# Rework of the end of the expert loop: position of the overflow branch, the last block's activation, the final combine and the output norm

A Trainium2 kernel in Tile, reviewed for correctness before it was run.

## The reference

~~~python
import jax, jax.numpy as jnp
from jax import lax
import numpy as np
D_MODEL = 1024
BATCH = 1
SEQ = 512
DEPTH = 1
N_MEM = 256
EPS = 1e-6
MLSTM_HEADS = 4
MLSTM_HEAD_DIM = D_MODEL // MLSTM_HEADS
MLSTM_DIM = MLSTM_HEADS * MLSTM_HEAD_DIM
MLSTM_CHUNK = 128
CONV_WIDTH = 4
SGU_GROUPS = 8
SGU_GROUP_DIM = D_MODEL // SGU_GROUPS
SGU_DIM = SGU_GROUPS * SGU_GROUP_DIM
SGU_CHUNK = 128
N_BRANCH = 2
IN_WIDTHS = (2 * MLSTM_DIM, MLSTM_DIM, MLSTM_DIM, MLSTM_HEADS, MLSTM_HEADS, SGU_DIM, SGU_DIM, N_BRANCH * D_MODEL)
IN_DIM = sum(IN_WIDTHS)
SPLIT_POINTS = tuple(int(s) for s in np.cumsum(IN_WIDTHS)[:-1])
XATTN_HEADS = 4
XATTN_HEAD_DIM = D_MODEL // XATTN_HEADS
XATTN_DIM = XATTN_HEADS * XATTN_HEAD_DIM
MOE_GROUPS = 4
EXPERTS_PER_GROUP = 8
N_EXPERTS = MOE_GROUPS * EXPERTS_PER_GROUP
MOE_TOPK = 2
EXPERT_FF = D_MODEL // 2
MOE_BLOCK = 128
kernel_name = 'hybrid_mlstm_sgu_xattn_hmoe'
def rmsnorm(x, g):
    x32 = x.astype(jnp.float32)
    y = x32 * lax.rsqrt(jnp.mean(x32 * x32, axis=-1, keepdims=True) + EPS)
    return (y * g.astype(jnp.float32)).astype(x.dtype)
def causal_depthwise_conv(x, w, b):
    c = x.shape[-1]
    y = lax.conv_general_dilated(x, w[:, None, :].astype(x.dtype), window_strides=(1,),
                                 padding=[(CONV_WIDTH - 1, 0)],
                                 dimension_numbers=('NWC', 'WIO', 'NWC'),
                                 feature_group_count=c)
    return y + b.astype(x.dtype)
def mlstm_chunkwise(q, k, v, i_pre, f_pre):
    B, S, H, dh = q.shape
    L = MLSTM_CHUNK
    nc = S // L
    f32 = jnp.float32
    def to_chunks(a):
        return a.astype(f32).reshape(B, nc, L, H, dh).transpose(1, 0, 3, 2, 4)
    qc = to_chunks(q)
    kc = to_chunks(k) * (dh ** -0.5)
    vc = to_chunks(v)
    logf = jax.nn.log_sigmoid(f_pre.astype(f32)).reshape(B, nc, L, H).transpose(1, 0, 3, 2)
    ig = i_pre.astype(f32).reshape(B, nc, L, H).transpose(1, 0, 3, 2)
    causal = jnp.tril(jnp.ones((L, L), dtype=bool))
    def step(carry, inp):
        C, n, m = carry
        q_, k_, v_, lf, ic = inp
        b = jnp.cumsum(lf, axis=-1)
        dmat = jnp.where(causal, b[..., :, None] - b[..., None, :] + ic[..., None, :], -jnp.inf)
        inter = b + m[..., None]
        m_t = jnp.maximum(inter, jnp.max(dmat, axis=-1))
        dexp = jnp.exp(dmat - m_t[..., None])
        inter_w = jnp.exp(inter - m_t)
        s = jnp.einsum('bhtd,bhsd->bhts', q_, k_) * dexp
        num = jnp.einsum('bhts,bhsd->bhtd', s, v_) + inter_w[..., None] * jnp.einsum('bhtd,bhde->bhte', q_, C)
        den = jnp.sum(s, axis=-1) + inter_w * jnp.einsum('bhtd,bhd->bht', q_, n)
        h = num / jnp.maximum(jnp.abs(den), jnp.exp(-m_t))[..., None]
        b_last = b[..., -1]
        w_log = b_last[..., None] - b + ic
        m_new = jnp.maximum(b_last + m, jnp.max(w_log, axis=-1))
        decay = jnp.exp(b_last + m - m_new)
        ws = jnp.exp(w_log - m_new[..., None])
        C_new = decay[..., None, None] * C + jnp.einsum('bhs,bhsd,bhse->bhde', ws, k_, v_)
        n_new = decay[..., None] * n + jnp.einsum('bhs,bhsd->bhd', ws, k_)
        return (C_new, n_new, m_new), h
    init = (jnp.zeros((B, H, dh, dh), f32), jnp.zeros((B, H, dh), f32), jnp.zeros((B, H), f32))
    _, hs = lax.scan(step, init, (qc, kc, vc, logf, ig))
    return hs.transpose(1, 0, 3, 2, 4).reshape(B, S, H, dh).astype(q.dtype)
def spatial_gating(u, v, sgu_norm_g, w_s, b_s):
    B, S, _ = u.shape
    nc = S // SGU_CHUNK
    u = jax.nn.gelu(u)
    v = rmsnorm(jax.nn.gelu(v), sgu_norm_g)
    vb = v.reshape(B, nc, SGU_CHUNK, SGU_GROUPS, SGU_GROUP_DIM)
    w_causal = jnp.tril(w_s).astype(v.dtype)
    mixed = jnp.einsum('gts,bcsgd->bctgd', w_causal, vb) + b_s.T.astype(v.dtype)[:, :, None]
    return u * mixed.reshape(B, S, SGU_DIM)
def hybrid_mixer(xn, w_in, b_gate, b_if, conv_w, conv_b, mh_norm_g, sgu_norm_g, w_s, b_s, w_out):
    B, S, _ = xn.shape
    proj = xn @ w_in
    qk, v, o, i_pre, f_pre, u, sv, gates = jnp.split(proj, SPLIT_POINTS, axis=-1)
    qk = jax.nn.silu(causal_depthwise_conv(qk, conv_w, conv_b))
    q, k = jnp.split(qk, 2, axis=-1)
    b_i, b_f = jnp.split(b_if, 2)
    hd = (B, S, MLSTM_HEADS, MLSTM_HEAD_DIM)
    h = mlstm_chunkwise(q.reshape(hd), k.reshape(hd), v.reshape(hd), i_pre + b_i, f_pre + b_f)
    y_a = rmsnorm(h, mh_norm_g.reshape(MLSTM_HEADS, MLSTM_HEAD_DIM)).reshape(B, S, MLSTM_DIM) * jax.nn.sigmoid(o)
    y_b = spatial_gating(u, sv, sgu_norm_g, w_s, b_s)
    g_a, g_b = jnp.split(jax.nn.sigmoid(gates + b_gate), 2, axis=-1)
    return (g_a * y_a + g_b * y_b) @ w_out
def memory_cross_attention(xn, mn, w_xq, w_xkv, w_xo):
    B, S, _ = xn.shape
    M = mn.shape[1]
    q = (xn @ w_xq).reshape(B, S, XATTN_HEADS, XATTN_HEAD_DIM)
    k, v = jnp.split(mn @ w_xkv, 2, axis=-1)
    k = k.reshape(B, M, XATTN_HEADS, XATTN_HEAD_DIM)
    v = v.reshape(B, M, XATTN_HEADS, XATTN_HEAD_DIM)
    scores = jnp.einsum('bshd,bmhd->bhsm', q, k).astype(jnp.float32) * (XATTN_HEAD_DIM ** -0.5)
    p = jax.nn.softmax(scores, axis=-1).astype(v.dtype)
    out = jnp.einsum('bhsm,bmhd->bshd', p, v).reshape(B, S, XATTN_DIM)
    return out @ w_xo
def hierarchical_moe(xn, w_rg, b_rg, w_re, b_re, w1, w3, w2):
    B, S, D = xn.shape
    N = B * S
    xt = xn.reshape(N, D)
    g_logits = (xt @ w_rg + b_rg).astype(jnp.float32)
    g_idx = jnp.argmax(g_logits, axis=-1)
    p_g = jnp.take_along_axis(jax.nn.softmax(g_logits, axis=-1), g_idx[:, None], axis=1)
    e_logits = (xt @ w_re + b_re).astype(jnp.float32).reshape(N, MOE_GROUPS, EXPERTS_PER_GROUP)
    e_in_group = jnp.take_along_axis(e_logits, g_idx[:, None, None], axis=1)[:, 0]
    top_v, top_i = lax.top_k(e_in_group, MOE_TOPK)
    gate = p_g * jax.nn.softmax(top_v, axis=-1)
    expert = g_idx[:, None].astype(jnp.int32) * EXPERTS_PER_GROUP + top_i.astype(jnp.int32)
    A = N * MOE_TOPK
    e_flat = expert.reshape(A)
    tok_flat = jnp.repeat(jnp.arange(N, dtype=jnp.int32), MOE_TOPK)
    order = jnp.argsort(e_flat)
    e_sorted = e_flat[order]
    counts = jnp.bincount(e_flat, length=N_EXPERTS)
    starts = jnp.cumsum(counts) - counts
    padded = (counts + MOE_BLOCK - 1) // MOE_BLOCK * MOE_BLOCK
    pends = jnp.cumsum(padded)
    pstarts = pends - padded
    dest_sorted = (pstarts[e_sorted] + jnp.arange(A, dtype=jnp.int32) - starts[e_sorted]).astype(jnp.int32)
    n_blocks = -(-A // MOE_BLOCK) + N_EXPERTS
    P = n_blocks * MOE_BLOCK
    buf_tok = jnp.zeros((P,), jnp.int32).at[dest_sorted].set(tok_flat[order])
    block_expert = jnp.minimum(
        jnp.searchsorted(pends, jnp.arange(n_blocks, dtype=jnp.int32) * MOE_BLOCK, side='right'),
        N_EXPERTS - 1).astype(jnp.int32)
    def block_ffn(args):
        tok, e = args
        xb = xt[tok]
        hb = jax.nn.silu(xb @ w1[e]) * (xb @ w3[e])
        return hb @ w2[e]
    out_buf = lax.map(block_ffn, (buf_tok.reshape(n_blocks, MOE_BLOCK), block_expert)).reshape(P, D)
    dest = jnp.zeros((A,), jnp.int32).at[order].set(dest_sorted)
    y_assign = out_buf[dest].reshape(N, MOE_TOPK, D)
    y = jnp.einsum('nk,nkd->nd', gate.astype(xt.dtype), y_assign)
    return y.reshape(B, S, D)
def setup_inputs(seed: int = 0) -> dict:
    key = jax.random.key(seed)
    ks = jax.random.split(key, 32)
    D, L = D_MODEL, DEPTH
    def nrm(k, shape, scale):
        return jax.random.normal(k, shape, jnp.float32) * scale
    def gain(k, shape):
        return 1.0 + 0.02 * jax.random.normal(k, shape, jnp.float32)
    b_i = nrm(ks[4], (L, MLSTM_HEADS), 0.1)
    b_f = jnp.linspace(3.0, 6.0, MLSTM_HEADS, dtype=jnp.float32)[None, :] + nrm(ks[5], (L, MLSTM_HEADS), 0.1)
    return {
        'x': nrm(ks[0], (BATCH, SEQ, D), 1.0),
        'mem': nrm(ks[1], (BATCH, N_MEM, D), 1.0),
        'norm_mix_g': gain(ks[2], (L, D)),
        'w_in': nrm(ks[3], (L, D, IN_DIM), D ** -0.5),
        'b_gate': nrm(ks[6], (L, N_BRANCH * D), 0.02),
        'b_if': jnp.concatenate([b_i, b_f], axis=-1),
        'conv_w': nrm(ks[7], (L, CONV_WIDTH, 2 * MLSTM_DIM), CONV_WIDTH ** -0.5),
        'conv_b': nrm(ks[8], (L, 2 * MLSTM_DIM), 0.02),
        'mh_norm_g': gain(ks[9], (L, MLSTM_DIM)),
        'sgu_norm_g': gain(ks[10], (L, SGU_DIM)),
        'w_s': nrm(ks[11], (L, SGU_GROUPS, SGU_CHUNK, SGU_CHUNK), SGU_CHUNK ** -0.5),
        'b_s': gain(ks[12], (L, SGU_GROUPS, SGU_CHUNK)),
        'w_out': nrm(ks[13], (L, D, D), D ** -0.5),
        'norm_x_g': gain(ks[14], (L, D)),
        'norm_mem_g': gain(ks[15], (L, D)),
        'w_xq': nrm(ks[16], (L, D, XATTN_DIM), D ** -0.5),
        'w_xkv': nrm(ks[17], (L, D, 2 * XATTN_DIM), D ** -0.5),
        'w_xo': nrm(ks[18], (L, XATTN_DIM, D), XATTN_DIM ** -0.5),
        'norm_moe_g': gain(ks[19], (L, D)),
        'w_rg': nrm(ks[20], (L, D, MOE_GROUPS), D ** -0.5),
        'b_rg': nrm(ks[21], (L, MOE_GROUPS), 0.01),
        'w_re': nrm(ks[22], (L, D, N_EXPERTS), D ** -0.5),
        'b_re': nrm(ks[23], (L, N_EXPERTS), 0.01),
        'w1': nrm(ks[24], (L, N_EXPERTS, D, EXPERT_FF), D ** -0.5),
        'w3': nrm(ks[25], (L, N_EXPERTS, D, EXPERT_FF), D ** -0.5),
        'w2': nrm(ks[26], (L, N_EXPERTS, EXPERT_FF, D), EXPERT_FF ** -0.5),
        'norm_f_g': gain(ks[27], (D,)),
    }
def reference(x, mem, norm_mix_g, w_in, b_gate, b_if, conv_w, conv_b, mh_norm_g, sgu_norm_g, w_s, b_s, w_out,
              norm_x_g, norm_mem_g, w_xq, w_xkv, w_xo, norm_moe_g, w_rg, b_rg, w_re, b_re, w1, w3, w2, norm_f_g):
    for l in range(DEPTH):
        x = x + hybrid_mixer(rmsnorm(x, norm_mix_g[l]), w_in[l], b_gate[l], b_if[l], conv_w[l], conv_b[l],
                             mh_norm_g[l], sgu_norm_g[l], w_s[l], b_s[l], w_out[l])
        x = x + memory_cross_attention(rmsnorm(x, norm_x_g[l]), rmsnorm(mem, norm_mem_g[l]),
                                       w_xq[l], w_xkv[l], w_xo[l])
        x = x + hierarchical_moe(rmsnorm(x, norm_moe_g[l]), w_rg[l], b_rg[l], w_re[l], b_re[l],
                                 w1[l], w3[l], w2[l])
    return rmsnorm(x, norm_f_g)
_drawn_inputs = setup_inputs
def setup_inputs(seed=0):
    import zlib
    import numpy as np
    out = dict(_drawn_inputs(seed))
    spreads = {}
    factors = {'norm_mix_g': 2.834,
     'b_gate': 8.0,
     'conv_b': 30.15,
     'mh_norm_g': 11.865,
     'sgu_norm_g': 5.347,
     'b_s': 5.262,
     'norm_x_g': 8.0,
     'norm_mem_g': 8.0,
     'b_rg': 64.0,
     'b_re': 44.352,
     'norm_f_g': 9.71,
     'norm_moe_g': 8.0,
     'w_rg': 3.081,
     'w_re': 3.091,
     'w1': 2.882,
     'w3': 2.7,
     'w2': 2.694}
    for name, (base, spread) in spreads.items():
        noise = np.random.default_rng([zlib.crc32(name.encode()), seed]).standard_normal(out[name].shape)
        drawn = base * np.exp(spread * noise) if base else spread * noise
        out[name] = __import__('jax').numpy.asarray(drawn.astype(out[name].dtype))
    for name, factor in factors.items():
        out[name] = (out[name] * factor).astype(out[name].dtype)
    return out
~~~

## The kernel before

This version passed the check below.

Parts that the change does not touch are left out, as marked.

~~~python
from collections import deque
from contextlib import ExitStack
import numpy as np
import concourse.bass as bass
import concourse.tile as tile
from concourse import mybir
from concourse._compat import with_exitstack
import concourse._compat as _compat
def _warn_once_fixed(msg, *args, **kwargs):
    pass
_compat.warn_once_per_call_stack = _warn_once_fixed
_compat.log.warn_once_per_call_stack = _warn_once_fixed
try:
    import concourse.bass as _b
    _b.log.warn_once_per_call_stack = _warn_once_fixed
except Exception:
    pass
F32 = mybir.dt.float32
F32R = mybir.dt.float32r
BF = mybir.dt.bfloat16
I32 = mybir.dt.int32
AF = mybir.ActivationFunctionType
OP = mybir.AluOpType
AX = mybir.AxisListType
P = 128
D = 1024
S = 512
T = S // P
NMEM = 256
TM = NMEM // P
H = 4
DH = 256
EPS = 1e-6
NE = 32
FF = 512
CAP = 64
BIG = 1e30
SLOT = 2048
NSLOT = 19
POS = 16
NBLK = NE + 2
DYN = 4
@with_exitstack
def trunk(ctx: ExitStack, tc: tile.TileContext, a: dict, out: bass.AP, dbg=None):
    nc = tc.nc
    PE, DV, AC, PO = nc.tensor, nc.vector, nc.scalar, nc.gpsimd
    cst = ctx.enter_context(tc.tile_pool(name="cst", bufs=1))
    big = ctx.enter_context(tc.tile_pool(name="big", bufs=1))
    psp = ctx.enter_context(tc.tile_pool(name="psp", bufs=1, space=bass.MemoryType.PSUM))
    drm = ctx.enter_context(tc.tile_pool(name="drm", bufs=1, space=bass.MemoryType.DRAM))
    ctx.enter_context(tc.manual_schedule())
    def dump(name, ap):
        if dbg is not None and name in dbg:
            nc.sync.dma_start(dbg[name], ap)
    def view(pool, shape, dt, name, tag, bufs, width):
        free = shape[1:]
        n = int(np.prod(free))
        t = pool.tile([P, n], dt, name=name, tag=tag, bufs=bufs, padded_shape=[P, width])[0:shape[0]]
# ... lines 59 to 62 left out
        return t
    def slot(shape, dt=F32, name="m8"):
        return view(big, shape, dt, name, "m8", NSLOT, SLOT * (2 if dt == BF else 1))
    def k4(shape, dt=F32, name="k4"):
# ... lines 67 to 71 left out
    def md(shape, dt=F32, name="md"):
        return view(big, shape, dt, name, "md", 5, T * NBLK * (2 if dt == BF else 1))
    def bank(shape, dt=F32, name="ps"):
        return view(psp, shape, dt, name, "ps", 8, 512)
    def warm(a_, b_, n, ps=None):
        if ps is None:
            ps = bank([P, 512], name="wu")
# ... lines 79 to 83 left out
    x_sb = cst.tile([P, T, D], F32, name="x_sb")
# ... lines 85 to 88 left out
    def bcast(v, n, tl):
        nc.gpsimd.dma_start(tl, bass.AP(tensor=v.tensor, offset=v.offset, ap=[[0, P], [1, n]]))
    def gain(name, src, eng=None):
        g = k4([P, D], name=name)
        (eng or nc.gpsimd).dma_start(g, bass.AP(tensor=src.tensor, offset=src.offset, ap=[[0, P], [1, D]]))
        return g
    g_mix = gain("g_mix", a["norm_mix_g"], nc.scalar)
    ident = cst.tile([P, P], F32, name="ident")
# ... lines 97 to 99 left out
    mhalf = cst.tile([P, 16], F32, name="mhalf")
# ... lines 101 to 179 left out
    def rstd_of(ssq, n, width, r=None):
# ... lines 181 to 185 left out
        return r
    def rstd_tok(src, dst):
        ssq = sm([P, 1], name="ssq")
        AC.activation(dst, src, AF.Square, accum_out=ssq)
        return rstd_of(ssq, 1, D)
    def norm_tok(src, g, dst, r=None):
        if r is None:
            r = rstd_tok(src, dst)
        DV.scalar_tensor_tensor(dst, src, r, g, op0=OP.mult, op1=OP.mult)
    def transposed(src, hi, lo, t):
        ps = bank([P, 4, P], name="pT")
        for k in range(4):
# ... lines 198 to 204 left out
    def turn(xs, parts, t):
        for i in range(2):
            transposed(xs[:, i * 512:(i + 1) * 512], parts[0][i], parts[1][i], t)
    def norms(n, src, g, parts):
        xs = {}
        for t in range(n + 2):
# ... lines 211 to 215 left out
            yield
    def three(ps, lh, ll, rh, rl, first, last):
        PE.matmul(ps, lh, rh, start=first, stop=False)
        PE.matmul(ps, ll, rh, start=False, stop=False)
        PE.matmul(ps, lh, rl, start=False, stop=last)
    def tok_unit(ps, parts, kh, w, t, first, last, mid=None):
        hi, lo = w
        ts = slice(t * P, (t + 1) * P)
# ... lines 224 to 280 left out
    vec = cst.tile([P, 96], F32, name="vec")
    wif = cst.tile([P, 8, 8], F32, name="wif")
    nc.sync.dma_start(wif, w_in[:, I0:I0 + 8].rearrange("(k p) c -> p k c", p=P))
    bif = cst.tile([64, 1], F32, name="bif")
# ... lines 285 to 337 left out
    def if_block():
# ... lines 339 to 347 left out
        for k in range(8):
            xh, xl = xn[0][k // 4][:, k % 4], xn[1][k // 4][:, k % 4]
            PE.matmul(ps[0:36], wh[:, k], xh, start=k == 0, stop=False)
            PE.matmul(ps[0:36], wh[:, k], xl, start=False, stop=False)
            PE.matmul(ps[0:36], wl[:, k], xh, start=False, stop=k == 7)
        gi = k2([4, S], name="gi")
        DV.tensor_scalar(gi, ps[0:4], bif[0:4], None, op0=OP.add)
# ... lines 355 to 363 left out
        AC.copy(lf, f)
        mxt = slot([36, 2, 512], F32R, name="mxt")
        sel, mx2 = mxt[:, 0].rearrange("p (h q) -> p h q", q=P), mxt[:, 1]
        sel_ = k2([36, 4, P], name="sel_")
# ... lines 368 to 374 left out
        for j in range(T):
            js = slice(j * P, (j + 1) * P)
            DV.tensor_tensor_scan(b[:, js], ones_r, lf[:, js], 0.0, op0=OP.mult, op1=OP.add)
        ap = gi
        DV.tensor_sub(ap, ap, b)
        mx = k2([4, S], name="mx")
        mt = lf
        for j in range(T):
            js = slice(j * P, (j + 1) * P)
            ini = 0.0 if j == 0 else mt[:, j * P - 1:j * P]
            DV.tensor_tensor_scan(mx[:, js], ap[:, js], ap[:, js], ini, op0=OP.max, op1=OP.max)
            DV.tensor_add(mt[:, js], b[:, js], mx[:, js])
        yield
# ... lines 388 to 390 left out
        for i in range(T):
            cur = ap[:, i * P:(i + 1) * P]
            srcs[i, i] = cur
            for j in range(i + 1, T):
# ... lines 395 to 398 left out
        for _ in range(5):
            yield
        pc = bank([P, 14, 4], name="pcol")
        for n, kk in enumerate(sorted(srcs)):
            PE.transpose(pc[:, n], srcs[kk], ident[0:4, 0:4])
        for j in range(T):
            PE.transpose(pc[:, 10 + j], mt[:, j * P:(j + 1) * P], ident[0:4, 0:4])
        cols = cst.tile([P, 14, 4], F32, name="cols")
        AC.copy(cols[:, 0:10], pc[:, 0:10])
        AC.activation(cols[:, 10:14], pc[:, 10:14], AF.Exp, scale=-1.0)
        idx = {kk: n for n, kk in enumerate(sorted(srcs))}
        AC.copy(mx2[0:4], mx)
# ... lines 411 to 413 left out
    def mlstm(hb):
        cols, idx, sel, mx2 = gates["g"]
        hns = slot([P, T, 512], name="ya")
        ya[hb] = hns
        stl = slot([P, 10 * P], F32R, name="stl")
        for hh in range(2):
            h = 2 * hb + hh
            q, k = qk[0, hb], qk[1, hb]
            mb = bank([P, S], name="mb")
            PE.matmul(mb, sel[:, h], mx2, start=True, stop=True)
            st, at = {}, 0
            for i in range(T):
                n = (T - i) * P
                ps = bank([P, S], name="sc")[:, 0:n]
                for c in range(2):
                    three(ps, *(x[:, 2 * hh + c, i * P:(i + 1) * P] for x in k),
# ... lines 430 to 433 left out
                for j in range(i, T):
                    AC.activation(de[:, (j - i) * P:(j - i + 1) * P],
                                  dg if j == i else mb[:, j * P:(j + 1) * P], AF.Exp, scale=-1.0,
                                  bias=cols[:, idx[i, j], h:h + 1])
                de = de[:, 0:n]
# ... lines 439 to 450 left out
            for j in range(T):
                ps = bank([P, S], name="pv")
                for i in range(j + 1):
                    sh, sl_ = (x[:, (j - i) * P:(j - i + 1) * P] for x in st[i])
                    PE.matmul(ps[:, 0:DH + 2], sh, vt[h][:, i], start=i == 0, stop=False)
                    PE.matmul(ps[:, 0:DH], sh, vl[hb][:, i, hh], start=False, stop=False)
                    PE.matmul(ps[:, 0:DH + 2], sl_, vt[h][:, i], start=False, stop=i == j)
                if behind:
                    rs = rstd_of(behind[1], 1, DH)
# ... lines 460 to 474 left out
    def o_block(hb):
        og[hb] = slot([P, T, 512], name="og")
        def evac(t, ps):
            AC.activation(og[hb][:, t], ps, AF.Sigmoid)
# ... lines 479 to 493 left out
    def sgu_prep():
        wsn = slot([P, 8, P], name="wsn")
        nc.gpsimd.dma_start(wsn, a["w_s"][0].rearrange("g t s -> t g s"))
        PO.affine_select(wsn, wsn, pattern=[[0, 8], [-1, P]], base=0, channel_multiplier=1,
                         compare_op=OP.is_ge, fill=0.0)
        sgw["t"] = [slot([P, 8, P], F32R, name=n) for n in ("wsTh", "wsTl")]
        for _ in range(4):
            yield
        for i in range(2):
            ps = bank([P, 4, P], name="pws")
            for k in range(4):
                PE.transpose(ps[:, k], wsn[:, 4 * i + k], ident)
            hi, lo = (x[:, 4 * i:4 * i + 4] for x in sgw["t"])
            AC.copy(hi, ps)
            DV.tensor_sub(lo, ps, hi.bitcast(F32))
            yield
    for hb in range(2):
        v_block(hb)
        if hb == 0:
            pv_ = bank([P, 96], name="pvec")
            PE.transpose(pv_, vrow, ident[0:96, 0:96])
            AC.copy(vec, pv_)
            g_mh = gain("g_mh", a["mh_norm_g"])
            side.append(if_block())
        qk_block(hb, 0)
# ... lines 519 to 526 left out
        side.append(gated(hb))
    g_sgu = gain("g_sgu", a["sgu_norm_g"])
    sv = {}
    svq = cst.tile([P, 2, T], F32, name="svq")
    def sv_block(hb):
        sv[hb] = slot([P, T, 512], name="sv")
        def evac(t, ps):
            AC.activation(sv[hb][:, t], ps, AF.Gelu_apprx_tanh)
# ... lines 535 to 544 left out
    def sv_parts(hb):
        raw, sv[hb] = sv[hb], [slot([P, T, 512], F32R, name=n) for n in ("svh", "svl")]
        for t in range(T):
            DV.scalar_tensor_tensor(raw[:, t], raw[:, t], svr[:, t:t + 1],
# ... lines 549 to 553 left out
    def u_block(hb):
        ub[hb] = slot([P, T, 512], name="ub")
        def evac(t, ps):
            AC.activation(ub[hb][:, t], ps, AF.Gelu_apprx_tanh)
        block_tok(xn, evac)
    def mix(hb):
        for gl in range(4):
            g = hb * 4 + gl
            gs = slice(gl * P, (gl + 1) * P)
            ps = bank([P, T, P], name="mixp")
            three(ps, *(x[:, g] for x in sgw["t"]), *(x[:, :, gs] for x in sv[hb]), True, True)
            DV.scalar_tensor_tensor(ub[hb][:, :, gs], ps, vec[:, 80 + g:81 + g], ub[hb][:, :, gs],
                                    op0=OP.add, op1=OP.mult)
            yield
    yT = ([], [])
    def turn_y(hb):
        for i in range(2):
            yT[i].append(slot([P, 4, S], F32R, name=f"y{'hl'[i]}"))
        for t in range(T):
            transposed(ya[hb][:, t], yT[0][hb], yT[1][hb], t)
# ... lines 574 to 585 left out
    def half_tok(parts, kh, c, pumps=1):
        w = nxt()
        ahead()
        for t in range(T):
            ps = bank([P, 512], name="acc")
            tok_unit(ps, parts, kh, w, t, True, True)
            xs = x_sb[:, t, c * 512:(c + 1) * 512]
            DV.tensor_add(xs, xs, ps)
            pump(pumps)
    g_mem = gain("g_mem", a["norm_mem_g"])
    memT = (slot([P, 8, NMEM], F32R, name="memh"), slot([P, 8, NMEM], F32R, name="meml"))
    mparts = ([memT[0][:, 0:4], memT[0][:, 4:8]], [memT[1][:, 0:4], memT[1][:, 4:8]])
    mem_sb = {}
    def mem_src(t):
        return mem_sb[t]
    for t in range(TM):
        mem_sb[t] = k4([P, D], name="mem")
        nc.gpsimd.dma_start(mem_sb[t], a["mem"][0, t * P:(t + 1) * P])
    side.append(turn_y(1))
    half_tok(yT, 0, 0)
# ... lines 606 to 608 left out
    half_tok(yT, 1, 0)
    g_x = gain("g_x", a["norm_x_g"])
    half_tok(yT, 1, 1)
    drain()
    dump("x1", x_sb)
    w1, w3, w2 = a["w1"][0], a["w3"][0], a["w2"][0]
    wt = {}
    def half_load(w, k, name):
        t = slot([P, k, 2048 // k], name=name)
        nc.sync.dma_start(t, w)
        return t
    def block_loads(tag, e):
        def up_half(w, kh):
            if isinstance(e, int):
                return w[e].rearrange("(p h k) c -> p h k c", h=2, k=4)[:, kh]
            return w[bass.ds(e, 1)].rearrange("o (p h k) c -> p (o h) k c", h=2, k=4)[:, kh]
        def down_half(kh):
            if isinstance(e, int):
                return w2[e].rearrange("(p h k) c -> p h k c", h=2, k=2)[:, kh]
            return w2[bass.ds(e, 1)].rearrange("o (p h k) c -> p (o h) k c", h=2, k=2)[:, kh]
        r = []
        for kh in range(2):
# ... lines 631 to 637 left out
    def moe_load(n):
        for _ in range(min(n, len(todo))):
            e, i = todo.popleft()
            if i == 0:
                six[:] = block_loads(e, e if e < DYN else nc.values_load(
                    permi[0:1, b_of(e):b_of(e) + 1], engines=[mybir.EngineType.SP], min_val=0, max_val=NE - 1))
            k, f = six[i]
            wt[k] = f()
    def b_of(e):
        return e if e <= POS else e + 1
    def e_of(b):
        return b if b <= POS else b - 1
    kt = [slot([P, 8, NMEM], F32R, name=f"kt{i}") for i in range(2)]
    vm = [slot([P, TM, D], F32R, name=f"vm{i}") for i in range(2)]
    xq_in = xparts()
    side.append(norms(T, lambda t: x_sb[:, t], g_x, xq_in))
    for c in range(2):
        def evac(t, ps, c=c):
            cs = slice(c * 512, (c + 1) * 512)
            AC.copy(vm[0][:, t, cs], ps)
            DV.tensor_sub(vm[1][:, t, cs], ps, vm[0][:, t, cs].bitcast(F32))
        block_tok(mparts, evac, nt=TM)
    for c in range(2):
# ... lines 661 to 668 left out
    def attn(hb):
        pTs, prs = {}, {}
        def score(hh, tp):
            h = 2 * hb + hh
            ps = bank([P, 2, NMEM], name="xs")
            for tt in range(2):
                t = 2 * tp + tt
                for c in range(2):
                    qs = (2 * hh + c, slice(t * P, (t + 1) * P))
                    three(ps[:, tt], qx[hb][0][:, qs[0], qs[1]], qx[hb][1][:, qs[0], qs[1]],
                          kt[0][:, 2 * h + c], kt[1][:, 2 * h + c], c == 0, c == 1)
            nm = sm([P, 2], name="nm")
            DV.tensor_reduce(nm, ps, axis=AX.X, op=OP.max, negate=True)
            DV.tensor_scalar(nm, nm, DH ** -0.5, None, op0=OP.mult)
            pr = k2([P, 2, NMEM], name="pr")
# ... lines 684 to 692 left out
        def turn_p(hh, tp):
            if tp == 0:
                pTs[hh] = [k4([P, TM, S], F32R, name="pT_sb") for _ in range(2)]
            pr = prs[hh, tp]
            pt = bank([P, TM, 2, P], name="pT")
            for m in range(TM):
                for tt in range(2):
                    PE.transpose(pt[:, m, tt], pr[:, tt, m * P:(m + 1) * P], ident)
            hi, lo = (x[:, :, tp * 256:(tp + 1) * 256] for x in pTs[hh])
            pt = pt.rearrange("p m a b -> p m (a b)")
            AC.copy(hi, pt)
            DV.tensor_sub(lo, pt, hi.bitcast(F32))
        def pv(hh, eb):
            h = 2 * hb + hh
            ps = bank([P, S], name="po")
            for m in range(TM):
                es = slice(h * DH + eb * P, h * DH + (eb + 1) * P)
                three(ps, vm[0][:, m, es], vm[1][:, m, es], pTs[hh][0][:, m], pTs[hh][1][:, m],
                      m == 0, m == TM - 1)
# ... lines 712 to 719 left out
    for hb in range(2):
        qx[hb] = [slot([P, 4, S], F32R, name=f"qx{i}") for i in range(2)]
        def evac(m, ps, hb=hb):
            AC.copy(qx[hb][0][:, m], ps)
# ... lines 724 to 731 left out
    wr = k2([P, 8, 36], name="wr")
    nc.gpsimd.dma_start(wr[:, :, 0:4], a["w_rg"][0].rearrange("(k p) c -> p k c", p=P))
    nc.gpsimd.dma_start(wr[:, :, 4:36], a["w_re"][0].rearrange("(k p) c -> p k c", p=P))
    br = cst.tile([P, 36], F32, name="br")
    bcast(a["b_rg"][0], 4, br[:, 0:4])
# ... lines 737 to 750 left out
    io128 = cst.tile([P, P], F32, name="io128")
    PO.iota(io128, pattern=[[1, P]], base=0, channel_multiplier=0, allow_small_or_imprecise_dtypes=True)
    io32, io64 = io128[:, 0:NE], io128[:, 0:CAP]
    wgt = cst.tile([P, NE], F32, name="wgt")
    PO.iota(wgt, pattern=[[-1, NE]], base=2 * NE, channel_multiplier=0, allow_small_or_imprecise_dtypes=True)
    PO.memset(wgt[:, 0:DYN], 0.0)
    isp = cst.tile([P, NE], F32, name="isp")
    PO.memset(isp, 0.0)
    PO.memset(isp[:, POS:POS + 1], 1.0)
    io7 = cst.tile([P, 7], F32, name="io7")
    PO.iota(io7, pattern=[[CAP, 7]], base=CAP, channel_multiplier=0, allow_small_or_imprecise_dtypes=True)
    two_ = md([P, 2, P], BF, name="tri")
    tri, onesb = two_[:, 0], two_[:, 1]
# ... lines 764 to 767 left out
    g_moe = cst.tile([P, 8], F32, name="g_moe")
    nc.gpsimd.dma_start(g_moe, a["norm_moe_g"][0].rearrange("(p j) -> p j", j=8))
    DV.tensor_tensor(wr, wr, g_col[:, :, None].to_broadcast([P, 8, 36]), op=OP.mult)
    gl = cst.tile([P, T, 4], F32, name="gl")
    el = md([P, T, NE], name="el")
    ssq2 = cst.tile([P, T, 2], F32, name="ssq2")
    rr = cst.tile([P, T], F32, name="rr")
    NB = NBLK // 2
    tbl = cst.tile([P, T, NB, 6], F32R, name="tbl")
    tk0 = md([P, T, 2], name="tk0")
    PO.memset(tk0, 0.0)
    PO.iota(tk0[:, :, 0:1], pattern=[[P, T], [0, 1]], base=-S, channel_multiplier=1,
            allow_small_or_imprecise_dtypes=True)
    for t in range(T):
        PO.tensor_copy(tbl[:, t, :, 0:2], tk0[:, t, None, :].to_broadcast([P, NB, 2]))
    hcol = cst.tile([P, 1], F32, name="hcol")
    PO.memset(hcol[0:64], 2.0 * S)
    PO.memset(hcol[64:128], 2.0 * S + 1.0)
    xn_d = drm.tile([S, D], F32, name="xn_d")
    xT = {}
    def r_half(t, i):
        cs = slice(i * 512, (i + 1) * 512)
        ps = bank([P, 4, P], name="pT")
        for k in range(4):
            PE.transpose(ps[:, k], x_sb[:, t, (4 * i + k) * P:(4 * i + k + 1) * P], ident)
        sq = k2([P, 512], name="sq")
        AC.activation(sq, x_sb[:, t, cs], AF.Square, accum_out=ssq2[:, t, i:i + 1])
        xT[t, i] = k2([P, 4, P], name="xT")
        (DV.tensor_copy if (t, i) == (T - 1, 1) else AC.copy)(xT[t, i], ps)
        if i == 1:
            sq_ = sm([P, 1], name="sq2")
# ... lines 799 to 801 left out
    def r_logits(t, i):
        if i == 0:
            pl[t] = bank([P, 36], name="pl")
        for k in range(4):
            PE.matmul(pl[t], xT[t, i][:, k], wr[:, 4 * i + k], start=i == 0 and k == 0, stop=i == 1 and k == 3)
        if i == 1:
            for l, c in ((gl, slice(0, 4)), (el, slice(4, 36))):
                DV.scalar_tensor_tensor(l[:, t], pl[t][:, c], rr[:, t:t + 1], br[:, c], op0=OP.mult, op1=OP.add)
    def x_out(t):
        xw = k4([P, 8, P], name="xw")
        AC.activation(xw, x_sb[:, t].rearrange("p (q j) -> p j q", j=8), AF.Copy, scale=rr[:, t:t + 1])
        nc.scalar.dma_start(xn_d[t * P:(t + 1) * P], xw.rearrange("p j q -> p (j q)"))
    def routing(i):
        yield
        for t in range(T - 1):
            r_half(t, i)
            if t >= 1:
                if i == 1 and t == 1:
                    r_logits(0, 0)
                    r_logits(0, 1)
# ... lines 822 to 825 left out
        if i == 0:
            r_half(T - 1, i)
            r_logits(2, 0)
            r_logits(3, 0)
        else:
            r_logits(1, 0)
            r_half(T - 1, i)
# ... lines 833 to 843 left out
    moe_load(4)
    dump("x2", x_sb)
    def b2(ap, shape):
        return ap.to_broadcast(shape)
    def first_max(v, n, i):
        run = piece(n)
# ... lines 850 to 865 left out
    m2, oh2 = first_max(eg2, 8, 2)
    def spread(dst, src):
        DV.tensor_tensor(dst.rearrange("p t (g e) -> p t g e", g=4),
                         goh[:, :, :, None].to_broadcast([P, T, 4, 8]),
                         src[:, :, None, :].to_broadcast([P, T, 4, 8]), op=OP.mult)
    ch = md([P, T, 8], name="ch")
    DV.tensor_add(ch, oh1, oh2)
    A = md([P, T, NE], BF, name="A")
    spread(A, ch)
    warm(ident, x_sb[:, 0, 0:512], 4)
    pp = bank([P, 5, NE], name="pp")
    for t in range(T + 1):
        for s in range(min(t + 1, T)):
            PE.matmul(pp[:, t], tri if s == t else onesb, A[:, s], start=s == 0,
                      stop=s == min(t, T - 1))
    off_ = md([P, T, NE], name="offm")
    DV.tensor_scalar(off_, A, 4096.0, -4096.0, op0=OP.mult, op1=OP.add)
    posm = cst.tile([P, T, NBLK], F32, name="posm")
    DV.tensor_tensor(posm[:, :, 0:DYN], pp[:, 0:T, 0:DYN], off_[:, :, 0:DYN], op=OP.add)
    cume = cst.tile([P, NBLK], F32, name="cume")
    total = cst.tile([P, 1], I32, name="total")
    perm = cst.tile([P, NBLK], F32, name="perm")
    permi = cst.tile([P, NBLK], I32, name="permi")
    def gate_parts(b0, b1, src):
        for t in range(T):
            hi, lo = (tbl[:, t, b0 // 2:b1 // 2, 2 + q:6:2] for q in range(2))
            g_ = src[:, t].rearrange("p (n e) -> p n e", e=2)
            DV.tensor_copy(hi, g_)
            DV.tensor_tensor(lo, g_, hi.bitcast(F32), op=OP.subtract)
# ... lines 895 to 918 left out
    def places(gate):
        cnt = md([P, NE], name="cntf")
        DV.tensor_copy(cnt, pp[:, T])
        ov = md([P, NE], name="ov")
        DV.scalar_tensor_tensor(ov, cnt, float(CAP), wgt, op0=OP.is_gt, op1=OP.mult)
        DV.tensor_tensor(ov, ov, isp, op=OP.max)
        om = sm([P, 1], name="om")
# ... lines 926 to 929 left out
        R = 2 * T + 2
# ... lines 931 to 942 left out
        DV.tensor_copy(yy[:, :, POS:POS + 1], yv)
        def spaced(dst, src, second, c0=0):
            DV.tensor_copy(dst[:, :, c0:POS + 1], src[:, :, c0:POS + 1])
            DV.tensor_copy(dst[:, :, POS + 2:NBLK - 1], src[:, :, POS + 1:NE])
            DV.tensor_scalar(dst[:, :, POS + 1:POS + 2], src[:, :, POS:POS + 1], second, None, op0=OP.add)
        cn = md([P, 2, NBLK], name="cn")
        DV.memset(cn, 0.0)
        spaced(cn[:, 1:2], yy[:, 2 * T + 1:2 * T + 2], 0.0)
        DV.tensor_copy(perm, cn[:, 1])
        DV.tensor_copy(permi, cn[:, 1])
        spaced(posm, yy[:, 0:T], -float(CAP), DYN)
        DV.memset(posm[:, :, NBLK - 1:NBLK], -4096.0)
        gb = md([P, T, NBLK], name="gb")
        DV.memset(gb[:, :, NBLK - 1:NBLK], 0.0)
        spaced(gb, yy[:, T:2 * T], 0.0)
        gate_parts(DYN, NBLK, gb[:, :, DYN:NBLK])
        spaced(cn[:, 0:1], yy[:, 2 * T:2 * T + 1], -float(CAP))
        c_ = cn[:, 0]
        DV.memset(c_[:, POS:POS + 1], 0.0)
# ... lines 962 to 970 left out
    def over(j, name):
# ... lines 972 to 978 left out
        DV.tensor_sub(b, b, j)
        DV.tensor_scalar(b, b, float(CAP), -float(CAP), op0=OP.mult, op1=OP.add)
        oe = md([P, NBLK], name="oe")
        DV.tensor_scalar(oe, io128[:, 0:NBLK], ej, None, op0=OP.is_equal)
        DV.tensor_tensor(le, oe, perm, op=OP.mult)
        DV.tensor_reduce(ej, le, axis=AX.X, op=OP.add)
        ei = cst.tile([P, 1], I32, name="ei" + name)
# ... lines 986 to 988 left out
        cur = cst.tile([P, T, 1], F32, name="cur" + name)
        DV.tensor_reduce(cur, pr, axis=AX.X, op=OP.add)
        DV.tensor_scalar(cur, cur, b, None, op0=OP.add)
        gg = cst.tile([P, T, 1, 2], F32R, name="gov" + name)
# ... lines 993 to 1001 left out
    def onehot(oh, i, ps_):
        DV.tensor_tensor(oh[:, :, i], io64[:, None, :].to_broadcast([P, T, CAP]),
                         ps_.to_broadcast([P, T, CAP]), op=OP.is_equal)
    def scaled(dst, ps, kk):
        DV.tensor_tensor(dst, ps, g_moe[:, kk:kk + 4, None].to_broadcast(list(dst.shape)), op=OP.mult)
    def onehots(p):
        oh = k2([P, T, 2, CAP], F32R, name="oh")
        for i in range(2):
            onehot(oh, i, posm[:, :, 2 * p + i:2 * p + i + 1])
        return oh
    def from_tokens(pg, oh, rhs, start=True):
        for t in range(T):
            PE.matmul(pg, oh[:, t].rearrange("p n c -> p (n c)"), rhs(t), start=t == 0, stop=t == T - 1)
    def gather(dst, pg, src, by, off):
        idx = sm([P, 1], I32, name="idx")
        DV.tensor_scalar(idx, pg[:, 0:1], by, off, op0=OP.mult, op1=OP.add)
        PO.memset(dst, 0.0)
        nc.gpsimd.indirect_dma_start(dst, None, src, bass.IndirectOffsetOnAxis(ap=idx, axis=0),
                                     bounds_check=src.shape[0] - 1, oob_is_err=False)
    def tokens_of(pg):
        tk = sm([P, 1], name="tk")
        DV.tensor_scalar(tk, pg[:, 0:1], float(S), None, op0=OP.add)
        return tk
    def gates_of(pg):
        gc = sm([P, 2], name="gc")
        for j in range(2):
            DV.tensor_reduce(gc[64:128, j:j + 1], pg[j * CAP:(j + 1) * CAP, 2 + 2 * j:4 + 2 * j], axis=AX.X, op=OP.add)
        return gc
    def gather_two(pg):
# ... lines 1031 to 1033 left out
    def gather_turn(xr):
        xg = k4([P, 8, 2 * CAP], name="xg")
        for i in range(2):
            pt = bank([P, 4, P], name="pgT")
            for k in range(4):
                PE.transpose(pt[:, k], xr[:, (4 * i + k) * P:(4 * i + k + 1) * P], ident)
            scaled(xg[:, 4 * i:4 * i + 4], pt, 4 * i)
        return xg
    def slots_T(tk):
        oT_ = k2([P, T, P], F32R, name="ohT")
        for t in range(T):
            DV.tensor_scalar(oT_[:, t], io128, tk, -float(t * P), op0=OP.subtract, op1=OP.is_equal)
        return oT_
    def up(w, xg, par, loads=0, ps=None):
        if ps is None:
            ps = bank([P, FF], name="h13")
        xs_ = slice(par * CAP, (par + 1) * CAP)
        for k in range(8):
            for i, n in enumerate("13"):
# ... lines 1053 to 1056 left out
        return ps
    def act(ps, gc, hh=None):
        if hh is None:
            hh = k2([P, FF], name="hh")
# ... lines 1061 to 1064 left out
        return hh
    def turn_h(hh, pt=None, hT=None):
        if pt is None:
            pt = bank([P, 4, 64], name="phT")
        for f in range(4):
            PE.transpose(pt[:, f], hh[64:128, f * P:(f + 1) * P], ident[64:128, 64:128])
        if hT is None:
            hT = k2([P, 4, 64], name="hT")
        AC.copy(hT, pt)
        return hT
    def down(w, hT, po=None):
        if po is None:
            po = [bank([P, 512], name="po") for _ in range(2)]
        for f in range(4):
            for dh in range(2):
                PE.matmul(po[dh][dh * 64:(dh + 1) * 64], hT[:, f], w["2", f // 2][:, f % 2, dh * 512:(dh + 1) * 512],
                          start=f == 0, stop=f == 3)
        return po
    def parts(po, o_h, o_l, par):
        for dh in range(2):
            d_, s_ = slice(par * 64, par * 64 + 64), slice(dh * 64, dh * 64 + 64)
            AC.copy(o_h[dh][d_], po[dh][s_])
            DV.tensor_sub(o_l[dh][d_], po[dh][s_], o_h[dh][d_].bitcast(F32))
    def combine(oT_, o_h, o_l, n, ts=range(T)):
        r = slice(0, n * CAP)
        for t in ts:
            for dh in range(2):
                cs = slice(dh * 512, (dh + 1) * 512)
                ps = bank([P, 512], name="pc")
                PE.matmul(ps, oT_[r, t], o_h[dh][r], start=True, stop=False)
                PE.matmul(ps, oT_[r, t], o_l[dh][r], start=False, stop=True)
                DV.tensor_add(x_sb[:, t, cs], x_sb[:, t, cs], ps)
    def halves(f, name):
        t = f([P, 2, 512], F32R, name=name)
        return [t[:, 0], t[:, 1]]
    def block(w, pos_, gate_):
        ba, bb, bc, bd = (bank([P, 512], name="b" + n) for n in "abcd")
        ta, o_l = (k2([P, 512], F32R, name=n) for n in ("ta", "tl"))
        tb, xg = (k2([P, 512], name=n) for n in ("tb", "xg1"))
        oh = ta.rearrange("p (t n c) -> p t n c", t=T, n=2)
# ... lines 1105 to 1114 left out
        for k in range(4):
            PE.transpose(pt[:, k], tb[:, k * P:(k + 1) * P], ident)
        xk = xg.rearrange("p (k c) -> p k c", k=8)
        for i in range(2):
            scaled(xk[:, 4 * i:4 * i + 4], pt[:, :, i * 64:(i + 1) * 64], 4 * i)
        oT_ = slots_T(tk)
        hh = act(up(w, xk, 0, ps=ba), gc[:, 0:1], tb)
        warm(ident, x_sb[:, 0, 0:512], 2, bc)
        hT = turn_h(hh, bb[:, 0:4 * CAP].rearrange("p (k c) -> p k c", k=4),
                    xg[:, 0:4 * CAP].rearrange("p (k c) -> p k c", k=4))
        po, _ = down(w, hT, (bd, bd))
        o_h = ta
        AC.copy(o_h, po)
        DV.tensor_sub(o_l, po, o_h.bitcast(F32))
        for t in range(T):
            two = ((ba, bb), (bc, bd))[t % 2]
            for q, o_ in enumerate((o_h, o_l)):
                for dh in range(2):
                    r = slice(dh * 64, dh * 64 + 64)
                    PE.matmul(two[dh], oT_[r, t], o_[r], start=q == 0, stop=q == 1)
            for dh in range(2):
                cs = slice(dh * 512, (dh + 1) * 512)
                DV.tensor_add(x_sb[:, t, cs], x_sb[:, t, cs], two[dh])
    def of_expert(e):
        return {k[1:]: v for k, v in wt.items() if k[0] == e}
    def left():
        more = nc.values_load(total[0:1, 0:1], min_val=0, max_val=NE)
        with tc.If(more > 0):
            jt = cst.tile([P, 1], F32, name="jt")
            PO.memset(jt, 0.0)
            with tc.For_i(0, more):
                ei1, cur1, gov1 = over(jt, "1")
                ov1 = nc.values_load(ei1[0:1, 0:1], engines=[mybir.EngineType.SP], min_val=0, max_val=NE - 1)
                w = {k[1:]: f() for k, f in block_loads("x", ov1)}
                block(w, cur1, lambda t: gov1[:, t, 0])
                DV.tensor_scalar(jt, jt, 1.0, None, op0=OP.add)
    pgs, gcs, tks, xrs, xgs, ohs, ups = {}, {}, {}, {}, {}, {}, {}
    def table(p):
        pgs[p] = bank([P, 6], name="pgate")
        from_tokens(pgs[p], ohs.pop(p), lambda t: tbl[:, t, p])
        xrs[p] = gather_two(pgs[p])
        tks[p] = tokens_of(pgs[p])
        gcs[p] = gates_of(pgs[p])
    LASTB = NE
    def up_of(b):
        ups[b] = up(of_expert(e_of(b)), xgs[b // 2], b % 2, 0 if b == POS else 2)
    for p in range(2):
        oh = ohs[p] = onehots(p)
        pgs[p] = bank([P, 6], name="pgate")
        from_tokens(pgs[p][:, 0:2], oh, lambda t: tbl[:, t, p, 0:2])
        xrs[p] = gather_two(pgs[p])
        tks[p] = tokens_of(pgs[p])
    gate = gating()
    for p in range(2):
        pg = bank([P, 6], name="pgate")
        from_tokens(pg[:, 2:6], ohs.pop(p), lambda t: tbl[:, t, p, 2:6])
        gcs[p] = gates_of(pg)
    xgs[0] = gather_turn(xrs.pop(0))
    places(gate)
    up_of(0)
    late = None
    for b in range(LASTB + 1):
        p, par = divmod(b, 2)
        w = of_expert(e_of(b))
        hh = act(ups.pop(b), gcs[p][:, par:par + 1])
        if b < LASTB:
            up_of(b + 1)
        else:
            warm(ident, x_sb[:, 0, 0:512], 2)
            left()
            g_f = gain("g_f", a["norm_f_g"])
        hT = turn_h(hh)
        if par == 0:
            if p + 1 < NB:
                xgs[p + 1] = gather_turn(xrs.pop(p + 1))
            if late:
                combine(*late)
            oT_ = slots_T(tks[p])
            if p + 2 < NB:
                ohs[p + 2] = onehots(p + 2)
        elif p + 2 < NB:
            table(p + 2)
        po = down(w, hT)
        if par == 0:
            o_h, o_l = halves(k4, "o_h"), halves(k4, "o_l")
        parts(po, o_h, o_l, par)
        if b != POS:
            moe_load(2)
        late = (oT_, o_h, o_l, 1 + par)
    of = out[0].rearrange("(t p) d -> p t d", p=P)
    ys, sl, rl = {}, {}, {}
    def l_square(t):
        ys[t] = slot([P, D], name="yo")
        sl[t] = sm([P, 1], name="ssq")
        AC.activation(ys[t], x_sb[:, t], AF.Square, accum_out=sl[t])
    def l_scale(t, cs, eng=DV):
        y = ys[t][:, cs]
        if eng is AC:
            AC.activation(y, x_sb[:, t, cs], AF.Copy, scale=rl[t])
            PO.tensor_tensor(y, y, g_f[:, cs], op=OP.mult)
        else:
            eng.scalar_tensor_tensor(y, x_sb[:, t, cs], rl[t], g_f[:, cs], op0=OP.mult, op1=OP.mult)
        nc.sync.dma_start(of[:, t, cs], y)
    whole = slice(0, D)
    for t in range(T):
        combine(*late, ts=(t,))
        if t >= 1:
            rl[t - 1] = rstd_of(sl[t - 1], 1, D)
        l_square(t)
        if t == 2:
            l_scale(0, whole)
    dump("x3", x_sb)
    l_scale(1, whole)
    rl[T - 1] = rstd_of(sl[T - 1], 1, D)
    l_scale(T - 2, whole)
    l_scale(T - 1, slice(512, D), AC)
    l_scale(T - 1, slice(0, 512))
_INS = ['x', 'mem', 'norm_mix_g', 'w_in', 'b_gate', 'b_if', 'conv_w', 'conv_b', 'mh_norm_g', 'sgu_norm_g',
        'w_s', 'b_s', 'w_out', 'norm_x_g', 'norm_mem_g', 'w_xq', 'w_xkv', 'w_xo', 'norm_moe_g', 'w_rg', 'b_rg',
        'w_re', 'b_re', 'w1', 'w3', 'w2', 'norm_f_g']
def kernel(**inputs):
    import concourse.bacc as _bacc
    from concourse.bass_utils import run_bass_kernel_spmd as _run
    nc = _bacc.Bacc("TRN2", target_bir_lowering=False, num_devices=1)
    arrays, args = {}, {}
    for name in _INS:
        v = np.ascontiguousarray(inputs[name])
        arrays[f"in_{name}"] = v
        args[name] = nc.dram_tensor(f"in_{name}", v.shape, mybir.dt.from_np(v.dtype), kind="ExternalInput").ap()
    o = nc.dram_tensor("out_0", (1, S, D), F32, kind="ExternalOutput").ap()
    with tile.TileContext(nc) as tc:
        trunk(tc, args, o)
    r = _run(nc, [arrays], core_ids=[0])
    return r.results[0]["out_0"]
~~~

## The change

The change shortens the serial tail after the last expert block. The runtime-conditional overflow pass and the load of the final norm gain move two blocks earlier. The last block's activation is issued straight after the previous block's down projection. The last full pair and the final half pair are then summed in the same PSUM banks, with the earlier pair's matmuls for the first three token tiles issued before the last block's outputs are ready, so each half row of `x_sb` takes one add instead of two.

~~~diff
--- before.py
+++ after.py
@@ -1171,37 +1171,43 @@
         gcs[p] = gates_of(pg)
     xgs[0] = gather_turn(xrs.pop(0))
     places(gate)
     up_of(0)
-    late = None
+    late, hhs = None, {}
+    def act_of(b):
+        hhs[b] = act(ups.pop(b), gcs[b // 2][:, b % 2:b % 2 + 1])
     for b in range(LASTB + 1):
         p, par = divmod(b, 2)
         w = of_expert(e_of(b))
-        hh = act(ups.pop(b), gcs[p][:, par:par + 1])
         if b < LASTB:
+            act_of(b)
             up_of(b + 1)
-        else:
-            warm(ident, x_sb[:, 0, 0:512], 2)
-            left()
-            g_f = gain("g_f", a["norm_f_g"])
-        hT = turn_h(hh)
+        hT = turn_h(hhs.pop(b))
         if par == 0:
             if p + 1 < NB:
                 xgs[p + 1] = gather_turn(xrs.pop(p + 1))
-            if late:
+            if late and b < LASTB:
                 combine(*late)
             oT_ = slots_T(tks[p])
             if p + 2 < NB:
                 ohs[p + 2] = onehots(p + 2)
         elif p + 2 < NB:
             table(p + 2)
         po = down(w, hT)
+        if b == LASTB - 1:
+            act_of(LASTB)
         if par == 0:
             o_h, o_l = halves(k4, "o_h"), halves(k4, "o_l")
         parts(po, o_h, o_l, par)
         if b != POS:
             moe_load(2)
-        late = (oT_, o_h, o_l, 1 + par)
+        if b == LASTB - 2:
+            left()
+            g_f = slot([P, D], name="g_f")
+            src = a["norm_f_g"]
+            nc.gpsimd.dma_start(g_f, bass.AP(tensor=src.tensor, offset=src.offset, ap=[[0, P], [1, D]]))
+        if b < LASTB:
+            late = (oT_, o_h, o_l, 1 + par)
     of = out[0].rearrange("(t p) d -> p t d", p=P)
     ys, sl, rl = {}, {}, {}
     def l_square(t):
         ys[t] = slot([P, D], name="yo")
@@ -1215,15 +1221,31 @@
         else:
             eng.scalar_tensor_tensor(y, x_sb[:, t, cs], rl[t], g_f[:, cs], op0=OP.mult, op1=OP.mult)
         nc.sync.dma_start(of[:, t, cs], y)
     whole = slice(0, D)
+    pc = {}
+    def close(t, pair, first, last):
+        o_t, h, l, n = pair
+        r = slice(0, n * CAP)
+        for dh in range(2):
+            if first:
+                pc[t, dh] = bank([P, 512], name="pc")
+            PE.matmul(pc[t, dh], o_t[r, t], h[dh][r], start=first, stop=False)
+            PE.matmul(pc[t, dh], o_t[r, t], l[dh][r], start=False, stop=last)
+            if last:
+                cs = slice(dh * 512, (dh + 1) * 512)
+                DV.tensor_add(x_sb[:, t, cs], x_sb[:, t, cs], pc[t, dh])
+    end = (oT_, o_h, o_l, 1)
+    for t in range(T - 1):
+        close(t, late, True, False)
     for t in range(T):
-        combine(*late, ts=(t,))
+        if t == T - 1:
+            close(t, late, True, False)
+        close(t, end, False, True)
         if t >= 1:
             rl[t - 1] = rstd_of(sl[t - 1], 1, D)
         l_square(t)
-        if t == 2:
-            l_scale(0, whole)
+    l_scale(0, whole)
     dump("x3", x_sb)
     l_scale(1, whole)
     rl[T - 1] = rstd_of(sl[T - 1], 1, D)
     l_scale(T - 2, whole)
~~~

## The check

The check is the build for the chip, then a run in the instruction-level simulator with its race detector on. The run must end, and the outputs must be finite and agree with the reference within bounds. The ways it can end:

A. it passes
B. a data race: two accesses to the same memory (SBUF, PSUM or DRAM) that nothing orders, a PSUM bank conflict among them
C. a semaphore race: a wait that different increments can meet, or an increment or clear that is not ordered with a wait and can change what the wait sees
D. deadlock or hang: instructions wait on each other for ever, whether the build finds the cycle, the simulator stops, or the run times out
E. NaN or inf turns up in an output or on the way
F. wrong values: finite, but they differ from the reference by more than the check allows
G. a read of memory that was never written or still holds another tile's data, or an access out of bounds
H. the build refuses the kernel: no space, an operand or instruction that the hardware rules do not allow, or a check of the builder such as low-precision accumulation
I. the chip stops the program with an error

## The review, before the run

**Loop trips.** `LASTB` is 32 and `NB` is 17.
- At b=30, `act_of(30)` and `up_of(31)` run. `xgs[16]` is built, pair 14 is combined, and `left()` follows `parts` and `moe_load`.
- At b=31, `act_of(31)` and `up_of(32)` run. After `down`, `act_of(32)` fills `hhs[32]`, and `late` becomes pair 15 with n=2.
- At b=32, `hhs.pop(32)` finds its entry. `combine` is skipped, `oT_`, `o_h` and `o_l` are new tiles, and `late` is kept.

Every block gets one `act`, one `down` and one combine. Pair 15 is closed through `late` and pair 16 through `end`.

**Moved `left()`.** It only adds into `x_sb`, so its place among the other adds does not matter to the sum. Its inputs (`posm`, `perm`, `cume`, `total`, `tbl`) were finished in `places`. What matters is what stays live across the branch and loop:
- PSUM: `ups[31]` holds one bank with its group already stopped. `block` takes four, which makes 5 of 8.
- m8: expert 30's two w2 halves and all six halves of expert 31 are live. The overflow weights add six and `g_f` one, so at most 15 of 19.
- k2: pair 15's `oT_` plus the five in `block` (`ta`, `tl`, `tb`, `xg1`, and the `oT_` from `slots_T`). The old position also held `hh(32)`, so pressure falls.
- k4: `xgs[16]`, `o_h` and `o_l` are live, and the visible part of `block` takes none. Later, `late` and `end` hold four together. An even trip already held about four, with `late`'s two, `xrs[p+1]` and `xgs[p+1]` before `combine`. Moving `g_f` to `slot` avoids a fifth.
- `sm`: `tks[16]`, `gcs[15]` and `gcs[16]` are live beside the block's `idx`, `tk` and `gc`. That is two more than before, and the `sm` definition is not shown. A shared tag with several buffers suffices.

**Weights in flight.** `todo` should be empty by b=30. Assuming `up` loads two tiles at two points, about 184 loads plus the initial ones cover 192. Expert 31's tiles may still be arriving when the loop is entered. Tile orders such DMAs, and the old position likewise had w2 tiles that were first read after it.

**Final accumulation.** `close(t, late, True, False)` opens six banks for t=0..2. Two more open at t=3, after the earlier ones have been closed and added. The two `po` banks of block 32 fit beside the six and are released by `parts`, which comes earlier in program order. No allocation waits on a later instruction.

Each bank has one group: `start` on the first matmul only, `stop` on the last. The Trainium skill's PSUM page says a starting matmul clears written bits over its own bank, so groups open in separate banks do not disturb each other.

Contraction is 128 rows for `late` and 64 for `end`. Both write the same 128 output partitions, in order on one engine. `end` reads only rows 0:64, which `parts(..., 0)` wrote. The unwritten rows 64:128 are never read.

**Output norm.** `rl[0]` exists from t=1, and `l_scale(0, whole)` now follows the loop, so three `rl` values are live together. `l_square(t)` follows the add that closes token tile t. `ys` takes four m8 slots beside `g_f`. The `g_f` DMA uses the same access pattern as `gain` and is assigned before `l_scale` reads it.

**Names.** The new `pc`, `src`, `end` and `close` clash with nothing visible; `if_block` has its own local `pc`.

**Numerics.** The pairs are now summed in fp32 PSUM before the add. The change is rounding only.

**Least trusted place:** the runtime branch in the middle of the loop, with `ups[31]`, two gate tiles and possibly weight DMAs live across it, and an `sm` pool whose depth is not visible.

Chances: A 79, B 3, C 2, D 7, E 1, F 3, G 2, H 2, I 1.

Forecast: A.

## The result

The version passed the check. It also gave the right result on a Trainium2 chip.

## Which parts matter

Each of these was run through the same check:

- the change without its part at lines 1219 to 1225 (from `for t in range(T):`) of the kernel before: gave wrong values ("output 0 (1, 512, 1024): relative error 1.620e-01 (under 2e-2 is asked for); farthest at (0, 424, 490): 12.77493667602539 for -34.777305603027344")

## Why

**Bookkeeping of the pairs.** This is the only place a run decides.
- With `LASTB = NE`, the trips are b = 0..32. At b = 30, `combine(*late)` adds pair 14. At b = 31, `late` becomes pair 15 with `1 + par` = 2.
- At b = 32, `if late and b < LASTB:` skips the combine and `if b < LASTB:` keeps `late`. `oT_`, `o_h` and `o_l` are rebuilt for pair 16, and `end = (oT_, o_h, o_l, 1)` takes them. Each pair reaches `x_sb` once.

Without the part at lines 1219 to 1225, the tail is again `combine(*late, ts=(t,))`. With the loop's new guard, that `late` is pair 15. Pair 16, which holds block 32, is computed and never added. Tokens sent to that block lose an expert's share. That fits the finite but wrong output, with a relative error of 1.620e-01.

The mirror slips follow from the code and were not run. Without the guard on `combine`, pair 15 would be added twice. Without the guard on `late`, pair 15 would never be added and pair 16 would be added twice.

**The shared PSUM groups.** For each `(t, dh)` one bank takes four matmuls in code order on one engine. `close(t, late, True, False)` starts the group, and `close(t, end, False, True)` adds to it and stops it. `DV.tensor_add` runs only under `if last:`.

Each open group has a bank to itself. The Trainium skill's page on PSUM says a starting matmul clears the written bits over its whole bank on the 32-partition quadrants it writes. These groups write all 128 partitions, so two of them open in one bank would have lost a partial sum.

**Bank count.** Six banks are opened for t = 0..2. With the two `po` banks of block 32, that makes the eight of the tag. `parts` empties those two and stands earlier in the code. Token tile 3's two banks therefore wait only on earlier readers, and no cycle forms.

**Half-filled tiles.** Block 32 has `par` = 0, so `parts` writes rows 0:64 of `o_h` and `o_l`. In `end`, n = 1 gives `r = slice(0, n * CAP)`, the same 64 rows. With n = 2 the matmul would read 64 rows never written in those tiles. A zero in `oT_` would not cancel a NaN there. This was not run.

**The last activation.** `act_of(LASTB)` runs at b = 31, after `up_of(32)` in the same trip filled `ups[32]`. `gcs[16]` dates from `table(16)` at b = 29. At b = 32, `hhs.pop(b)` finds the entry.

**The moved `left()`.** It follows `parts` and `moe_load` of b = 30. The live bank is `ups[31]`, and `block` takes four more, so five of eight are used in the lines shown. On the "m8" tag, block 31's two w2 halves, block 32's six halves, six overflow tiles and `g_f` make 15 of 19. In the lines shown, the branch's one lasting effect is to add into `x_sb`, so its place among the other adds changes rounding alone.

**The final norm.** `l_square(t)` follows the add that closes tile t. The load of `g_f` stands in trip b = 30, ahead of the `l_scale` calls that read it. `l_scale(0, whole)` now keeps `rl[0]` alive to the end of the loop, and the build accepted that.

**Not settled.** No run shows whether `tc.If(more > 0)` was taken, or how often its loop went round. The margins of the "k2", "k4" and `sm` tags rest on lines left out. No run tests the new place of `left()`, the early activation or the new home of `g_f` on its own.

## On a chip

The simulator pass alone would leave open whether accumulation split over two calls of `close` behaves the same on silicon, where the Trainium skill's page on PSUM says a mistake with the bits gives wrong numbers and no error; the chip run here gave the right result. It stays open whether either run entered the body under `tc.If(more > 0)`, which depends on the inputs; this rests on the code.

## The review in hindsight

The forecast was right. The deciding step was the trip count: "Every block gets one `act`, one `down` and one combine. Pair 15 is closed through `late` and pair 16 through `end`." The run with the old tail agrees, since it breaks exactly that count and gives wrong values.

The counts of five banks of eight and 15 slots of 19 hold when recounted from the lines shown, including the shift by one in `e_of` that makes block 31 the user of index 30. The row argument, "`end` reads only rows 0:64", also holds.

One gap is real. The review named the branch in the loop as the place of least trust. It never said that the guard on `combine`, the guard on `late` and the new tail are a single change that fails silently if any one is missing. A deadlock over slots would have been found at build time; a pair left out or added twice shows only in the numbers.

## What to carry to other kernels

When the last trip of a loop carrying pending work is peeled off, list every pending item and count how often it is added, with the guards and the tail taken together. Here the new guards with the old tail dropped one block and gave finite wrong values. When one accumulation is split over two calls, check that no other group that writes the same 32-partition quadrants is open in its bank, because a starting matmul clears the written bits of the whole bank on the quadrants it writes.
